# Early partial products for the gated column blocks, reloaded x tiles, reordered chunks and a larger slot pool

A Trainium2 kernel in Tile, reviewed for correctness before it was run.

## The reference

~~~python
import jax, jax.numpy as jnp
from jax import lax
import numpy as np
D_MODEL = 4096
BATCH = 1
SEQ = 256
DEPTH = 1
GRID_W = 64
CTX_LEN = 256
EXPAND = 2
MIX_W = EXPAND * D_MODEL
LRU_W = MIX_W // 2
POOL_W = MIX_W - LRU_W
LRU_HEADS = 16
LRU_HEAD_DIM = LRU_W // LRU_HEADS
CONV_W = 4
CONV_LEFT = 1
LRU_C = 8.0
POOL_WINDOWS = (2, 4, 8, 16)
POOL_GROUPS = len(POOL_WINDOWS)
POOL_GROUP_DIM = POOL_W // POOL_GROUPS
EPS = 1e-6
kernel_name = 'hybrid_rglru_pool_dit_block'
def rmsnorm(x, g):
    xf = x.astype(jnp.float32)
    y = xf * lax.rsqrt(jnp.mean(xf * xf, axis=-1, keepdims=True) + EPS) * g.astype(jnp.float32)
    return y.astype(x.dtype)
def modulate(h, shift, scale):
    return h * (1.0 + scale) + shift
def depthwise_conv(u, w, b):
    L = u.shape[1]
    up = jnp.pad(u, ((0, 0), (CONV_LEFT, CONV_W - 1 - CONV_LEFT), (0, 0)))
    y = b
    for k in range(CONV_W):
        y = y + up[:, k:k + L] * w[k]
    return y
def rglru_coeffs(u, lam, w_r, b_r, w_i, b_i):
    uf = u.astype(jnp.float32)
    Bn, L, _ = uf.shape
    uh = uf.reshape(Bn, L, LRU_HEADS, LRU_HEAD_DIM)
    r = jax.nn.sigmoid(jnp.einsum('blhi,hij->blhj', uh, w_r.astype(jnp.float32)).reshape(Bn, L, LRU_W) + b_r.astype(jnp.float32))
    i = jax.nn.sigmoid(jnp.einsum('blhi,hij->blhj', uh, w_i.astype(jnp.float32)).reshape(Bn, L, LRU_W) + b_i.astype(jnp.float32))
    log_a = (-LRU_C * jax.nn.softplus(-lam.astype(jnp.float32))) * r
    a = jnp.exp(log_a)
    b = jnp.sqrt(-jnp.expm1(2.0 * log_a)) * (i * uf)
    return a, b
def linear_scan(a, b, h0, reverse, return_seq):
    aT = jnp.swapaxes(a, 0, 1)
    bT = jnp.swapaxes(b, 0, 1)
    def step(h, ab):
        at, bt = ab
        h = at * h + bt
        return h, (h if return_seq else None)
    h_last, hs = lax.scan(step, h0, (aT, bT), reverse=reverse)
    return (jnp.swapaxes(hs, 0, 1) if return_seq else None), h_last
def rglru_branch(xa_lat, xa_ctx, conv_w, conv_b, lam, w_r, b_r, w_i, b_i, ctx_out):
    u_lat = depthwise_conv(xa_lat, conv_w, conv_b)
    u_ctx = depthwise_conv(xa_ctx, conv_w, conv_b)
    ys_lat, ys_ctx = [], []
    for d, reverse in enumerate((False, True)):
        a_c, b_c = rglru_coeffs(u_ctx, lam[d], w_r[d], b_r[d], w_i[d], b_i[d])
        h0 = jnp.zeros((u_ctx.shape[0], LRU_W), jnp.float32)
        hs_c, h_c = linear_scan(a_c, b_c, h0, reverse, ctx_out)
        a_l, b_l = rglru_coeffs(u_lat, lam[d], w_r[d], b_r[d], w_i[d], b_i[d])
        hs_l, _ = linear_scan(a_l, b_l, h_c, reverse, True)
        ys_lat.append(hs_l)
        ys_ctx.append(hs_c)
    y_lat = ys_lat[0] + ys_lat[1]
    y_ctx = (ys_ctx[0] + ys_ctx[1]) if ctx_out else None
    return y_lat, y_ctx
def centred_mean(v, w):
    L = v.shape[-2]
    left = w // 2
    right = w - 1 - left
    S = jnp.concatenate([jnp.zeros_like(v[..., :1, :]), lax.cumsum(v, axis=v.ndim - 2)], axis=-2)
    t = np.arange(L)
    lo = np.maximum(t - left, 0)
    hi = np.minimum(t + right, L - 1) + 1
    sums = jnp.take(S, jnp.asarray(hi), axis=-2) - jnp.take(S, jnp.asarray(lo), axis=-2)
    cnt = jnp.asarray((hi - lo).astype(np.float32))[:, None]
    return sums / cnt
def pool_branch(u, w_pool, b_pool, scale):
    uf = u.astype(jnp.float32)
    grp = uf.reshape(uf.shape[:-1] + (POOL_GROUPS, POOL_GROUP_DIM))
    outs = [centred_mean(grp[..., g, :], w) - grp[..., g, :] for g, w in enumerate(POOL_WINDOWS)]
    z = jnp.stack(outs, axis=-2)
    y = jnp.einsum('...gi,gij->...gj', z, w_pool.astype(jnp.float32)).reshape(uf.shape) + b_pool
    return y * scale
def layer(x, ctx, c, c_ctx, w_ada, b_ada, g_norm, w_in, conv_w, conv_b, lam,
          w_r, b_r, w_i, b_i, w_pool, b_pool, pool_scale, w_out, last):
    D = D_MODEL
    Bn, L, _ = x.shape
    rows = L // GRID_W
    ctx_out = not last
    mod = jax.nn.silu(c) @ w_ada + b_ada
    shift, scale, gate = jnp.split(mod, 3, axis=-1)
    h = modulate(rmsnorm(x, g_norm), shift[:, None], scale[:, None])
    proj = h @ w_in
    xa, xb, ga, gb = jnp.split(proj, [LRU_W, MIX_W, MIX_W + LRU_W], axis=-1)
    if ctx_out:
        mod_c = jax.nn.silu(c_ctx) @ w_ada + b_ada
        shift_c, scale_c, gate_c = jnp.split(mod_c, 3, axis=-1)
        hc = modulate(rmsnorm(ctx, g_norm), shift_c, scale_c)
        proj_c = hc @ w_in
    else:
        mod_c = jax.nn.silu(c_ctx) @ w_ada[:, :2 * D] + b_ada[:2 * D]
        shift_c, scale_c = jnp.split(mod_c, 2, axis=-1)
        hc = modulate(rmsnorm(ctx, g_norm), shift_c, scale_c)
        proj_c = hc @ w_in[:, :LRU_W]
    xa_c = proj_c[..., :LRU_W]
    ya, ya_c = rglru_branch(xa, xa_c, conv_w, conv_b, lam, w_r, b_r, w_i, b_i, ctx_out)
    yb = pool_branch(xb.reshape(Bn, rows, GRID_W, POOL_W), w_pool, b_pool, pool_scale).reshape(Bn, L, POOL_W)
    mixed = jnp.concatenate([ya * jax.nn.silu(ga.astype(jnp.float32)),
                             yb * jax.nn.silu(gb.astype(jnp.float32))], axis=-1).astype(x.dtype)
    x_new = (x + gate[:, None] * (mixed @ w_out)).astype(x.dtype)
    if ctx_out:
        _, xb_c, ga_c, gb_c = jnp.split(proj_c, [LRU_W, MIX_W, MIX_W + LRU_W], axis=-1)
        yb_c = pool_branch(xb_c, w_pool, b_pool, pool_scale)
        mixed_c = jnp.concatenate([ya_c * jax.nn.silu(ga_c.astype(jnp.float32)),
                                   yb_c * jax.nn.silu(gb_c.astype(jnp.float32))], axis=-1).astype(ctx.dtype)
        ctx_new = (ctx + gate_c * (mixed_c @ w_out)).astype(ctx.dtype)
    else:
        ctx_new = None
    return x_new, ctx_new
def setup_inputs(seed: int = 0) -> dict:
    key = jax.random.key(seed)
    ks = jax.random.split(key, 20)
    D = D_MODEL
    f32 = jnp.float32
    x = jax.random.normal(ks[0], (BATCH, SEQ, D), f32)
    c = jax.random.normal(ks[1], (BATCH, D), f32)
    ctx = jax.random.normal(ks[2], (BATCH, CTX_LEN, D), f32)
    c_ctx = jax.random.normal(ks[3], (D,), f32)
    w_ada = jax.random.normal(ks[4], (DEPTH, D, 3 * D), f32) * (0.5 * D ** -0.5)
    b_ada = 0.01 * jax.random.normal(ks[5], (DEPTH, 3 * D), f32)
    g_norm = 1.0 + 0.05 * jax.random.normal(ks[6], (DEPTH, D), f32)
    w_in = jax.random.normal(ks[7], (DEPTH, D, 2 * MIX_W), f32) * D ** -0.5
    conv_w = jax.random.normal(ks[8], (DEPTH, CONV_W, LRU_W), f32) * CONV_W ** -0.5
    conv_b = 0.01 * jax.random.normal(ks[9], (DEPTH, LRU_W), f32)
    a_target = jax.random.uniform(ks[10], (DEPTH, 2, LRU_W), f32, minval=0.9, maxval=0.999) ** (1.0 / LRU_C)
    lru_lambda = jnp.log(a_target) - jnp.log1p(-a_target)
    w_rgate = jax.random.normal(ks[11], (DEPTH, 2, LRU_HEADS, LRU_HEAD_DIM, LRU_HEAD_DIM), f32) * LRU_HEAD_DIM ** -0.5
    b_rgate = 0.01 * jax.random.normal(ks[12], (DEPTH, 2, LRU_W), f32)
    w_igate = jax.random.normal(ks[13], (DEPTH, 2, LRU_HEADS, LRU_HEAD_DIM, LRU_HEAD_DIM), f32) * LRU_HEAD_DIM ** -0.5
    b_igate = 0.01 * jax.random.normal(ks[14], (DEPTH, 2, LRU_W), f32)
    w_pool = jax.random.normal(ks[15], (DEPTH, POOL_GROUPS, POOL_GROUP_DIM, POOL_GROUP_DIM), f32) * POOL_GROUP_DIM ** -0.5
    b_pool = 0.01 * jax.random.normal(ks[16], (DEPTH, POOL_W), f32)
    pool_scale = 1.0 + 0.1 * jax.random.normal(ks[17], (DEPTH, POOL_W), f32)
    w_out = jax.random.normal(ks[18], (DEPTH, MIX_W, D), f32) * MIX_W ** -0.5
    g_final = 1.0 + 0.05 * jax.random.normal(ks[19], (D,), f32)
    return {'x': x, 'c': c, 'ctx': ctx, 'c_ctx': c_ctx, 'w_ada': w_ada, 'b_ada': b_ada,
            'g_norm': g_norm, 'w_in': w_in, 'conv_w': conv_w, 'conv_b': conv_b,
            'lru_lambda': lru_lambda, 'w_rgate': w_rgate, 'b_rgate': b_rgate,
            'w_igate': w_igate, 'b_igate': b_igate, 'w_pool': w_pool, 'b_pool': b_pool,
            'pool_scale': pool_scale, 'w_out': w_out, 'g_final': g_final}
def reference(x, c, ctx, c_ctx, w_ada, b_ada, g_norm, w_in, conv_w, conv_b, lru_lambda,
              w_rgate, b_rgate, w_igate, b_igate, w_pool, b_pool, pool_scale, w_out, g_final):
    for l in range(DEPTH):
        x, ctx = layer(x, ctx, c, c_ctx, w_ada[l], b_ada[l], g_norm[l], w_in[l], conv_w[l], conv_b[l],
                       lru_lambda[l], w_rgate[l], b_rgate[l], w_igate[l], b_igate[l],
                       w_pool[l], b_pool[l], pool_scale[l], w_out[l], last=(l == DEPTH - 1))
    return rmsnorm(x, g_final)
_drawn_inputs = setup_inputs
def setup_inputs(seed=0):
    import zlib
    import numpy as np
    out = dict(_drawn_inputs(seed))
    spreads = {}
    factors = {'b_ada': 2.9,
     'g_norm': 2.701,
     'conv_b': 4.109,
     'b_rgate': 64.0,
     'b_igate': 64.0,
     'b_pool': 8.0,
     'pool_scale': 4.641}
    for name, (base, spread) in spreads.items():
        noise = np.random.default_rng([zlib.crc32(name.encode()), seed]).standard_normal(out[name].shape)
        drawn = base * np.exp(spread * noise) if base else spread * noise
        out[name] = __import__('jax').numpy.asarray(drawn.astype(out[name].dtype))
    for name, factor in factors.items():
        out[name] = (out[name] * factor).astype(out[name].dtype)
    return out
~~~

## The kernel before

This version passed the check below.

~~~python
from contextlib import ExitStack
import concourse.bass as bass
import concourse.tile as tile
from concourse import mybir
from concourse._compat import with_exitstack
F32 = mybir.dt.float32
F32R = mybir.dt.float32r
AF = mybir.ActivationFunctionType
ALU = mybir.AluOpType
ADD, SUB, MUL = ALU.add, ALU.subtract, ALU.mult
P = 128
D = 4096
KT = D // P
T = 256
T2 = 2 * T
HEADS = 16
KEEP = 8
DELAY = 8
GATE3 = (0.08, 0.7)
GATE_FROM, GATE_END = 0.9, 0.99
SPILL_Y = 10
EPS = 1e-6
POOL_ADDS = 3
EARLY = 4
NPREP = 3
LAGS = (0, 2, 5, 7, 10)
LRU_SPAN = 91
RAWB, HIB, LOB = 6, 4, 3
LOOK = 4
LOOK_A = 2
X_STEP = 3
SHARES = (16, 4, 11, 3, 0, 0, 0, 0, 0, 0, 0, 0)
CHUNKS = (2, 2, 4, 4, 4, 4, 4, 4, 4)
W = 1024
_VEC = {}
_n = 0
for _name, _cnt in (("b_ada", 96), ("g_norm", 32), ("conv_w", 128), ("conv_b", 32),
                    ("lam", 64), ("b_r", 64), ("b_i", 64), ("b_pool", 32),
                    ("pool_scale", 32), ("g_final", 32)):
    _VEC[_name] = (_n, _cnt)
    _n += _cnt
NVEC = _n
def spread(main, side, lo=0.0, hi=1.0):
    out, done, n = [], 0, len(main)
    a, b = lo * n, hi * n
    for i, m in enumerate(main):
        out.append(m)
        want = min(len(side), max(0, int((i + 1 - a) / (b - a) * len(side) + 1e-9)))
        while done < want:
            out.append(side[done])
            done += 1
    return out + side[done:]
@with_exitstack
def block_kernel(ctx, tc, xc, cvec, vecs, consts, w_ss, w_gate, w_xa, w_lat, w_pool, w_rec, w_out, out):
    nc = tc.nc
    act, dve, pe = nc.scalar, nc.vector, nc.tensor
    cpool = ctx.enter_context(tc.tile_pool(name="consts", bufs=1))
    spool = ctx.enter_context(tc.tile_pool(name="slots", bufs=61))
    tpool = ctx.enter_context(tc.tile_pool(name="temps", bufs=14))
    dram = ctx.enter_context(tc.tile_pool(name="spill", bufs=1, space=bass.MemoryType.DRAM))
    rawp = ctx.enter_context(tc.tile_pool(name="raw", bufs=RAWB))
    hip = ctx.enter_context(tc.tile_pool(name="hi", bufs=HIB))
    lop = ctx.enter_context(tc.tile_pool(name="lo", bufs=LOB))
    ps_mm = ctx.enter_context(tc.tile_pool(name="ps_mm", bufs=4, space=bass.MemoryType.PSUM))
    ps_2 = ctx.enter_context(tc.tile_pool(name="ps_2", bufs=2, space=bass.MemoryType.PSUM))
    def slot(name, dt=F32):
        return spool.tile([P, 512], dt, name=name, tag="s")
    def temp(name, dt=F32):
        return tpool.tile([P, 512], dt, name=name, tag="t")
    def mm_tile():
        return ps_mm.tile([P, 512], F32, name="mm", tag="mm")
    def wide_tile():
        return ps_2.tile([P, 1024], F32, name="wide", tag="wide")
    def load_raw(src):
        t = rawp.tile([P, W], F32, name="raw", tag="raw")
        nc.sync.dma_start(out=t, in_=src)
        return t
    def load_w(src, eng=None):
        raw = load_raw(src)
        hi = hip.tile([P, W], F32R, name="hi", tag="hi")
        act.copy(out=hi, in_=raw)
        lo = lop.tile([P, W], F32R, name="lo", tag="lo")
        (eng or dve).tensor_tensor(out=lo, in0=raw, in1=hi.bitcast(F32), op=SUB)
        return hi, lo
    def run(events):
        queues = {}
        for kind, look in (("w", LOOK), ("a", LOOK_A)):
            queues[kind] = [[e for e in events if e[0] == kind], [], 0, look]
        for e in events:
            if e[0] == "s":
                e[1]()
                continue
            for kind in ("w", "a"):
                q = queues[kind]
                q[2] += e[0] == kind
                while len(q[1]) < min(len(q[0]), q[2] + q[3]):
                    n = q[0][len(q[1])]
                    q[1].append(load_w(n[1], n[3]) if kind == "w" else load_raw(n[1]))
            q = queues[e[0]]
            r, q[1][q[2] - 1] = q[1][q[2] - 1], None
            e[2](r)
    def W_(src, f, eng=None):
        return ("w", src, f, eng)
    def A_(src, f):
        return ("a", src, f)
    def S_(f):
        return ("s", f)
    def split(hi, lo, src):
        act.copy(out=hi, in_=src)
        dve.tensor_tensor(out=lo, in0=src, in1=hi.bitcast(F32), op=SUB)
    cst = cpool.tile([P, 276], F32, name="cst")
    nc.sync.dma_start(out=cst, in_=consts)
    ident = cst[:, 0:4]
    sel = cst[:, 4:20].rearrange("p (v m) -> p v m", v=4)
    inv_cnt = cst[:, 20:276].rearrange("p (g t) -> p g t", g=4)
    sc = temp("sc")[:, 0:2 * KT].rearrange("p (k v) -> p k v", v=2)
    nc.sync.dma_start(out=sc, in_=cvec)
    vec = cpool.tile([P, NVEC], F32, name="vec")
    ones = cpool.tile([P, P], F32, name="ones")
    nc.gpsimd.memset(ones, 1.0)
    def vcol(name, i):
        o = _VEC[name][0] + i
        return vec[:, o:o + 1]
    def vrange(name, a, b):
        o = _VEC[name][0]
        return vec[:, o + a:o + b]
    sig = temp("sig")[:, 0:2 * KT].rearrange("p (k v) -> p k v", v=2)
    act.activation(out=sig, in_=sc, func=AF.Sigmoid)
    sc6 = cpool.tile([P, KT, 6], F32, name="sc6")
    nc.gpsimd.memset(sc6, 0.0)
    dve.tensor_tensor(out=sc6[:, :, 2:4], in0=sc, in1=sig, op=MUL)
    act.activation(out=sig, in_=sig, func=AF.Sqrt)
    def rstd_of(ps, r, v, s):
        dve.tensor_scalar(out=v, in0=ps, scalar1=1.0 / D, scalar2=EPS, op0=MUL, op1=ADD)
        act.activation(out=s, in_=v, func=AF.Sqrt)
        dve.reciprocal(out=r, in_=s)
        dve.tensor_tensor(out=v, in0=v, in1=r, op=MUL)
        dve.tensor_tensor(out=v, in0=v, in1=r, op=MUL)
        dve.scalar_tensor_tensor(out=r, in0=v, scalar=-3.0, in1=r, op0=ADD, op1=MUL)
    colA = cpool.tile([P, KT, 2], F32, name="colA")
    colB = cpool.tile([P, KT, 2], F32, name="colB")
    gate = cpool.tile([P, KT], F32, name="gate")
    b1, gn, gf = vrange("b_ada", 32, 64), vrange("g_norm", 0, 32), vrange("g_final", 0, 32)
    NC = len(CHUNKS)
    chunk_kt, ss_base, xa_base = [], [0], [0]
    k0 = 0
    for n in CHUNKS:
        chunk_kt.append((k0, n))
        k0 += n
        ss_base.append(ss_base[-1] + n * 8)
        xa_base.append(xa_base[-1] + n * 4)
    def take_rows(rows_ps, nv, width):
        rb = temp("rows")
        act.copy(out=rb[0:nv, :width], in_=rows_ps[0:nv, :width])
        return rb
    def to_cols(rb, nv, width, dst):
        cols = mm_tile()
        nb = width // P
        for b in range(nb):
            pe.matmul(out=cols[:, nv * b:nv * b + nv], lhsT=rb[0:nv, b * P:(b + 1) * P], rhs=ident[0:nv, 0:nv],
                      start=True, stop=True)
        dst(cols[:, 0:nv * nb].rearrange("p (b v) -> p b v", v=nv))
    def finish_mod(c, shift, scale):
        k0, n = chunk_kt[c]
        def b3(ap):
            return ap.unsqueeze(2).broadcast_to([P, n, 2])
        A, B = colA[:, k0:k0 + n, :], colB[:, k0:k0 + n, :]
        dve.tensor_tensor(out=B, in0=shift, in1=b3(vrange("b_ada", k0, k0 + n)), op=ADD)
        dve.tensor_tensor(out=A, in0=scale, in1=b3(b1[:, k0:k0 + n]), op=ADD)
        dve.tensor_tensor(out=A, in0=A, in1=b3(gn[:, k0:k0 + n]), op=MUL)
    def accumulate(raw, j, width, k, accs, nv, part, fins, first, last):
        seg = raw[:, j * width:(j + 1) * width]
        for v in range(nv):
            s = sc6[:, k, 2 + v:3 + v]
            if first:
                dve.tensor_scalar(out=accs[v][:, :width], in0=seg, scalar1=s, scalar2=None, op0=MUL)
            elif not last:
                dve.scalar_tensor_tensor(out=accs[v][:, :width], in0=seg, scalar=s, in1=accs[v][:, :width],
                                         op0=MUL, op1=ADD)
            else:
                for h in range(width // part):
                    fin = temp("fin")
                    cut = slice(h * part, (h + 1) * part)
                    dve.scalar_tensor_tensor(out=fin[:, :part], in0=seg[:, cut], scalar=s, in1=accs[v][:, cut],
                                             op0=MUL, op1=ADD)
                    fins[h, v] = fin
    def ada_units(c):
        k0, n = chunk_kt[c]
        part = n * P
        width = 2 * part
        per = W // width
        nt = KT // per
        shared = [i for i in range(nt) if (i + 1) * SHARES[c] // nt > i * SHARES[c] // nt]
        own = [i for i in range(nt) if i not in shared]
        total = len(shared) * per * 2 + (4 if own else 0)
        st = {"n": 0}
        def product(lhsT, rhs):
            if st["n"] == 0:
                st["rows"] = mm_tile()
            pe.matmul(out=st["rows"][0:4, :part], lhsT=lhsT, rhs=rhs, start=(st["n"] == 0), stop=(st["n"] == total - 1))
            st["n"] += 1
        def unit(i):
            def f(raw):
                for j in range(per):
                    k = i * per + j
                    if i in shared:
                        for h in range(2):
                            o = j * width + h * part
                            product(sc6[:, k, 2 - 2 * h:6 - 2 * h], raw[:, o:o + part])
                        continue
                    first = i == own[0] and j == 0
                    if first:
                        st["accs"] = [wide_tile(), wide_tile()]
                        st["fin"] = {}
                    accumulate(raw, j, width, k, st["accs"], 2, part, st["fin"], first, i == own[-1] and j == per - 1)
            return A_(w_ss[ss_base[c] + i], f)
        def rows():
            for m in range(4 if own else 0):
                product(sel[:, m, :], st["fin"][m // 2, m % 2][:, :part])
            st["rb"] = take_rows(st["rows"], 4, part)
        def cols():
            to_cols(st["rb"], 4, part, lambda cols: finish_mod(c, cols[:, :, 0:2], cols[:, :, 2:4]))
        return [unit(i) for i in range(nt)], S_(rows), S_(cols)
    def gate_units(grp):
        st = {}
        def unit(k):
            def f(raw):
                if k == 0:
                    st["accs"] = [wide_tile()]
                    st["fin"] = {}
                accumulate(raw, 0, W, k, st["accs"], 1, 512, st["fin"], k == 0, k == KT - 1)
            return A_(w_gate[grp, k], f)
        def rows():
            r = mm_tile()
            for h in range(2):
                pe.matmul(out=r[0:2, :], lhsT=sel[:, h, 0:2], rhs=st["fin"][h, 0], start=(h == 0), stop=(h == 1))
            st["rb"] = take_rows(r, 2, 512)
        def cols():
            o = grp * 8
            def dst(cols):
                g = gate[:, o:o + 8].rearrange("p (h b) -> p b h", h=2)
                bias = vrange("b_ada", 64 + o, 64 + o + 8).rearrange("p (h b) -> p b h", h=2)
                dve.tensor_tensor(out=g, in0=cols, in1=bias, op=ADD)
            to_cols(st["rb"], 2, 512, dst)
        return [unit(k) for k in range(KT)], S_(rows), S_(cols)
    hT = [None] * KT
    hc = [None] * KT
    def prep_h(k):
        def f():
            x = xt[k]
            if k >= CHUNKS[0]:
                dve.tensor_tensor(out=x, in0=x, in1=rstd, op=MUL)
            for v in range(2):
                xs = x[:, v * T:(v + 1) * T]
                act.activation(out=xs, in_=xs, func=AF.Identity, scale=colA[:, k, v:v + 1], bias=colB[:, k, v:v + 1])
            hi, lo = temp("hhi", F32R), temp("hlo", F32R)
            split(hi, lo, x)
            hc[k] = (hi, lo)
        return S_(f)
    def keep_h(k):
        def f():
            hi, lo = hc[k]
            t = slot("hT", F32R)
            act.copy(out=t[:, 0:T], in_=hi.bitcast(F32)[:, 0:T])
            act.copy(out=t[:, T:T2], in_=lo.bitcast(F32)[:, 0:T])
            hT[k] = t
            hc[k] = None
        return S_(f)
    acc = [None] * 32
    xa_sp = [None] * (2 * KEEP) + [dram.tile([P, 512], F32, name=f"xa_sp{o}") for o in range(2 * KEEP, 32)]
    ya_sp = [dram.tile([P, 512], F32, name=f"ya_sp{h}") for h in range(HEADS)]
    def xa_units(c):
        k0, n = chunk_kt[c]
        per = W // n // P
        def unit(i):
            def f(w):
                hi, lo = (t.rearrange("p (k m) -> p k m", k=n) for t in w)
                for j in range(per):
                    o = i * per + j
                    ps = mm_tile()
                    for k in range(n):
                        a, b = hc[k0 + k]
                        wh, wl = hi[:, k, j * P:(j + 1) * P], lo[:, k, j * P:(j + 1) * P]
                        pe.matmul(out=ps, lhsT=wh, rhs=a, start=(k == 0), stop=False)
                        pe.matmul(out=ps, lhsT=wh, rhs=b, start=False, stop=False)
                        pe.matmul(out=ps, lhsT=wl, rhs=a, start=False, stop=(k == n - 1))
                    if c == 0:
                        acc[o] = slot("acc")
                        act.copy(out=acc[o], in_=ps)
                    elif c < NC - 1 and o % 4 < POOL_ADDS:
                        part = temp("part")
                        act.copy(out=part, in_=ps)
                        nc.gpsimd.tensor_tensor(out=acc[o], in0=acc[o], in1=part, op=ADD)
                    else:
                        dve.tensor_tensor(out=acc[o], in0=ps, in1=acc[o], op=ADD)
                    if c == NC - 1 and o >= 2 * KEEP:
                        nc.sync.dma_start(out=xa_sp[o], in_=acc[o])
                        acc[o] = None
            return W_(w_xa[xa_base[c] + i], f, nc.gpsimd)
        return [unit(i) for i in range(32 // per)]
    s_neg = cpool.tile([P, 64], F32, name="s_neg")
    s_half = cpool.tile([P, 64], F32, name="s_half")
    def softplus():
        lam = vrange("lam", 0, 64)
        wk = temp("spw")
        neg, ab, sp, sn, q, q2, p = (wk[:, i * 64:(i + 1) * 64] for i in range(7))
        dve.tensor_scalar(out=neg, in0=lam, scalar1=-1.0, scalar2=None, op0=MUL)
        dve.tensor_tensor(out=ab, in0=lam, in1=neg, op=ALU.max)
        act.activation(out=sp, in_=ab, func=AF.Sigmoid)
        act.activation(out=sn, in_=ab, func=AF.Sigmoid, scale=-1.0)
        dve.scalar_tensor_tensor(out=q, in0=sp, scalar=2.0, in1=sn, op0=MUL, op1=ADD)
        dve.reciprocal(out=q, in_=q)
        dve.tensor_tensor(out=q, in0=q, in1=sn, op=MUL)
        dve.tensor_tensor(out=q2, in0=q, in1=q, op=MUL)
        dve.tensor_scalar(out=p, in0=q2, scalar1=2.0 / 19, scalar2=2.0 / 17, op0=MUL, op1=ADD)
        for m in (15, 13, 11, 9, 7, 5, 3, 1):
            dve.tensor_tensor(out=p, in0=p, in1=q2, op=MUL)
            dve.tensor_scalar(out=p, in0=p, scalar1=2.0 / m, scalar2=None, op0=ADD)
        dve.tensor_tensor(out=p, in0=p, in1=q, op=MUL)
        dve.tensor_scalar(out=neg, in0=neg, scalar1=0.0, scalar2=None, op0=ALU.max)
        dve.tensor_tensor(out=p, in0=p, in1=neg, op=ADD)
        dve.tensor_scalar(out=s_neg, in0=p, scalar1=-8.0, scalar2=None, op0=MUL)
        dve.tensor_scalar(out=s_half, in0=p, scalar1=4.0, scalar2=None, op0=MUL)
    ada = [ada_units(c) for c in range(NC)] + [([],)]
    xt = []
    first = ada[0][0] + list(ada[0][1:])
    def first_unit():
        e = first.pop(0)
        if e[0] == "s":
            e[1]()
        else:
            e[2](load_raw(e[1]))
    for k in range(KT):
        t = slot("x")
        nc.sync.dma_start(out=t, in_=xc[k])
        xt.append(t)
        if k == 0:
            ssq = temp("ssq")
            act.activation(out=ssq, in_=t, func=AF.Square)
        else:
            sq = temp("sq")
            act.activation(out=sq, in_=t, func=AF.Square)
            dve.tensor_tensor(out=ssq, in0=ssq, in1=sq, op=ADD)
        if k == 1:
            nc.sync.dma_start(out=vec, in_=vecs)
            dve.tensor_scalar(out=b1, in0=b1, scalar1=1.0, scalar2=None, op0=ADD)
            dve.tensor_scalar(out=gn, in0=gn, scalar1=-0.5, scalar2=None, op0=MUL)
            dve.tensor_scalar(out=gf, in0=gf, scalar1=-0.5, scalar2=None, op0=MUL)
        if k % X_STEP == X_STEP - 1 and len(first) > 2:
            first_unit()
    stat = mm_tile()
    pe.matmul(out=stat, lhsT=ones, rhs=ssq, start=True, stop=True)
    rstd = slot("rstd")
    rstd_of(stat, rstd, temp("v"), temp("s"))
    for k in range(CHUNKS[0]):
        dve.tensor_tensor(out=xt[k], in0=xt[k], in1=rstd, op=MUL)
    while first:
        first_unit()
    events = [prep_h(k) for k in range(CHUNKS[0])]
    early = 0
    for c in range(NC):
        main = xa_units(c)
        if c + 1 < NC:
            k1, n1 = chunk_kt[c + 1]
            preps = [prep_h(k) for k in range(k1, k1 + n1)]
            au, ar, ac = ada[c + 1]
            au = au[early:]
            nxt = ada[c + 2][0]
            cut = len(nxt) // EARLY
            lag = [nxt[cut * LAGS[i] // 10:cut * LAGS[i + 1] // 10] for i in range(4)]
            keeps = [keep_h(k) for k in range(chunk_kt[c][0], k1)]
            events += spread(main, au + lag[0] + [ar] + lag[1] + [ac] + lag[2] + preps[:NPREP] + lag[3]) + keeps + preps[NPREP:]
            early = cut
        else:
            events += main + [keep_h(k) for k in range(chunk_kt[c][0], KT)]
        if c == 1:
            events.append(S_(softplus))
    def lru_pieces(h):
        st = {}
        def conv(j):
            def f():
                if j == 0:
                    st["u"], st["hi"], st["lo"], st["ya"] = [], [], [], slot("ya")
                ct = 2 * h + j
                x = acc[ct]
                if x is None:
                    x = slot("xa")
                    nc.sync.dma_start(out=x, in_=xa_sp[ct])
                u = temp("u")
                act.activation(out=u, in_=x, func=AF.Identity, scale=vcol("conv_w", 32 + ct), bias=vcol("conv_b", ct))
                x3 = x.rearrange("p (s t) -> p s t", s=2)
                u3 = u.rearrange("p (s t) -> p s t", s=2)
                for tap, dst, src in ((0, slice(1, T), slice(0, T - 1)),
                                      (2, slice(0, T - 1), slice(1, T)),
                                      (3, slice(0, T - 2), slice(2, T))):
                    dve.scalar_tensor_tensor(out=u3[:, :, dst], in0=x3[:, :, src], scalar=vcol("conv_w", tap * 32 + ct),
                                             in1=u3[:, :, dst], op0=MUL, op1=ADD)
                hi, lo = temp("uhi", F32R), temp("ulo", F32R)
                split(hi, lo, u)
                st["u"].append(u)
                st["hi"].append(hi)
                st["lo"].append(lo)
            return S_(f)
        def gates(d):
            def f(w):
                wh, wl = (t.rearrange("p (g k m) -> p g k m", g=2, k=2) for t in w)
                st["ps"] = []
                for jo in range(2):
                    ps = wide_tile()
                    m = slice(jo * P, (jo + 1) * P)
                    for g in range(2):
                        o = ps[:, g * 512:(g + 1) * 512]
                        for k in range(2):
                            pe.matmul(out=o, lhsT=wh[:, g, k, m], rhs=st["hi"][k], start=(k == 0), stop=False)
                            pe.matmul(out=o, lhsT=wh[:, g, k, m], rhs=st["lo"][k], start=False, stop=False)
                            pe.matmul(out=o, lhsT=wl[:, g, k, m], rhs=st["hi"][k], start=False, stop=(k == 1))
                    st["ps"].append(ps)
            return W_(w_rec[h, d], f)
        def sigm(d, jo):
            def f():
                if jo == 0:
                    st["r"], st["i"], st["t"] = [], [], []
                ps = st["ps"][jo]
                col = d * 32 + 2 * h + jo
                r, i = temp("r"), temp("i")
                act.activation(out=r, in_=ps[:, 0:512], func=AF.Sigmoid, bias=vcol("b_r", col))
                act.activation(out=i, in_=ps[:, 512:1024], func=AF.Sigmoid, bias=vcol("b_i", col))
                dve.tensor_tensor(out=i, in0=i, in1=st["u"][jo], op=MUL)
                st["r"].append(r)
                st["i"].append(i)
            return S_(f)
        def expo(d):
            def f():
                for jo in range(2):
                    col = d * 32 + 2 * h + jo
                    t, r = temp("t"), st["r"][jo]
                    st["t"].append(t)
                    act.activation(out=t, in_=r, func=AF.Tanh, scale=s_half[:, col:col + 1])
                for jo in range(2):
                    col = d * 32 + 2 * h + jo
                    r = st["r"][jo]
                    act.activation(out=r, in_=r, func=AF.Exp, scale=s_neg[:, col:col + 1])
            return S_(f)
        def root(d):
            def f():
                for t in st["t"]:
                    act.activation(out=t, in_=t, func=AF.Sqrt)
            return S_(f)
        def scan(d, jo):
            def f():
                a, b, y = st["r"][jo], st["i"][jo], st["t"][jo]
                dst = st["ya"][:, jo * T:(jo + 1) * T]
                dve.scalar_tensor_tensor(out=y, in0=a, scalar=1.0, in1=y, op0=ADD, op1=MUL)
                dve.tensor_tensor(out=b, in0=b, in1=y, op=MUL)
                if d == 0:
                    dve.tensor_tensor_scan(out=y[:, T:T2], data0=a[:, T:T2], data1=b[:, T:T2], initial=0.0,
                                           op0=MUL, op1=ADD)
                    dve.tensor_tensor_scan(out=dst, data0=a[:, 0:T], data1=b[:, 0:T],
                                           initial=y[:, T2 - 1:T2], op0=MUL, op1=ADD)
                else:
                    dve.tensor_tensor_scan(out=y[:, ::-1], data0=a[:, ::-1], data1=b[:, ::-1], initial=0.0,
                                           op0=MUL, op1=ADD)
                    dve.tensor_tensor(out=dst, in0=dst, in1=y[:, 0:T], op=ADD)
                    if jo == 1:
                        nc.sync.dma_start(out=ya_sp[h], in_=st["ya"])
            return S_(f)
        def post(d):
            return [sigm(d, 0), sigm(d, 1), expo(d), root(d), scan(d, 0), scan(d, 1)]
        return [conv(0), conv(1)], [gates(0)] + post(0) + [gates(1)], post(1)
    def fold(ps, dst):
        tmp = temp("fold")
        act.copy(out=tmp[:, 0:T], in_=ps[:, T:T2])
        a, b = ps[:, 0:T], tmp[:, 0:T]
        if len(dst.shape) == 3:
            a = a.rearrange("p (r t) -> p r t", r=4)
            b = b.rearrange("p (r t) -> p r t", r=4)
        dve.tensor_tensor(out=dst, in0=a, in1=b, op=ADD)
    def block_units(srcs, rhs, evac):
        st = {}
        ng = len(srcs)
        def unit(i):
            def f(w):
                if i == 0:
                    st["ps"] = [mm_tile(), mm_tile()]
                hi, lo = (t.rearrange("p (k m) -> p k m", k=4) for t in w)
                for j in range(2):
                    ps = st["ps"][j]
                    for k in range(4):
                        a = rhs[4 * i + k]
                        first = i == 0 and k == 0
                        last = i == ng - 1 and k == 3
                        m = slice(j * P, (j + 1) * P)
                        pe.matmul(out=ps, lhsT=hi[:, k, m], rhs=a, start=first, stop=False)
                        pe.matmul(out=ps[:, 0:T], lhsT=lo[:, k, m], rhs=a[:, 0:T], start=False, stop=last)
                    if i == ng - 1:
                        evac(j, ps)
            return W_(srcs[i], f)
        return [unit(i) for i in range(ng)]
    yb = [None] * 16
    ya = [None] * 16
    pads = []
    def make_pads():
        for i in range(2):
            p = slot("pad")[:, 0:320].rearrange("p (r t) -> p r t", r=4)
            nc.gpsimd.memset(p, 0.0)
            pads.append(p)
    def pool_units(g):
        units = []
        z = [None] * 8
        win = 2 << g
        def evac_x(ct):
            def f(j, ps):
                pad = pads[j]
                mid = pad[:, :, 8:72]
                fold(ps, mid)
                cur, n, step = pad, 80, 1
                while step < win:
                    nxt = slot("pl")[:, 0:320].rearrange("p (r t) -> p r t", r=4)
                    n -= step
                    dve.tensor_tensor(out=nxt[:, :, 0:n], in0=cur[:, :, 0:n], in1=cur[:, :, step:step + n], op=ADD)
                    cur = nxt
                    step *= 2
                zf = slot("zf")[:, 0:T].rearrange("p (r t) -> p r t", r=4)
                o = 8 - win // 2
                cnt = inv_cnt[:, g:g + 1, :].broadcast_to([P, 4, 64])
                dve.tensor_tensor(out=zf, in0=cur[:, :, o:o + 64], in1=cnt, op=MUL)
                dve.tensor_tensor(out=zf, in0=zf, in1=mid, op=SUB)
                zz = slot("z", F32R)
                split(zz[:, 0:T], zz[:, T:T2], zf.rearrange("p r t -> p (r t)"))
                z[ct + j] = zz
            return f
        def evac_y(blk):
            def f(j, ps):
                ct = g * 8 + blk * 2 + j
                if j == 0:
                    yb[ct // 2] = slot("yb")
                dst = yb[ct // 2][:, j * T:(j + 1) * T]
                fold(ps, dst)
                dve.tensor_scalar(out=dst, in0=dst, scalar1=vcol("b_pool", ct), scalar2=vcol("pool_scale", ct),
                                  op0=ADD, op1=MUL)
            return f
        for blk in range(4):
            units += block_units([w_lat[g * 4 + blk, i] for i in range(8)], hT, evac_x(2 * blk))
        prods = []
        for blk in range(4):
            prods += block_units([w_pool[g, blk, i] for i in range(2)], z, evac_y(blk))
        return units, prods
    def gated_units(base, ymix, spilled):
        units = []
        def evac(blk):
            def f(j, ps):
                if j == 0 and spilled is not None:
                    ymix[blk] = slot("ya2") if blk < 12 else temp("ya3")
                    nc.sync.dma_start(out=ymix[blk], in_=spilled[blk])
                v, s = temp("gv"), temp("gs")
                fold(ps, v[:, 0:T])
                act.activation(out=s[:, 0:T], in_=v[:, 0:T], func=AF.Sigmoid)
                dst = ymix[blk][:, j * T:(j + 1) * T]
                dve.tensor_tensor(out=v[:, 0:T], in0=v[:, 0:T], in1=s[:, 0:T], op=MUL)
                dve.tensor_tensor(out=dst, in0=dst, in1=v[:, 0:T], op=MUL)
            return f
        for blk in range(16):
            units += block_units([w_lat[base + blk, i] for i in range(8)], hT, evac(blk))
        return units
    main, late = [], []
    for g in range(4):
        units, prods = pool_units(g)
        main += units[:DELAY] + late + units[DELAY:]
        late = prods
    units = gated_units(16, yb, None)
    main += units[:DELAY] + late + units[DELAY:] + gated_units(32, ya, ya_sp)
    rec = []
    prev = []
    for h in range(HEADS):
        conv, mid, post = lru_pieces(h)
        rec += conv + prev + mid
        prev = post
    rec += prev
    events.append(S_(make_pads))
    events += rec[:2]
    both = spread(main, rec[2:], 0.0, LRU_SPAN / 100)
    gu, gr, gc = gate_units(0)
    both = spread(both, gu, GATE_FROM, GATE_END)
    events += both[:-4] + [gr] + both[-4:-1] + [gc] + both[-1:]
    mix = [None] * 64
    def make_mix(n):
        def f():
            src = (yb + ya)[n]
            for j in range(2):
                t = slot("mix", F32R) if n < 30 else temp("mix2", F32R)
                split(t[:, 0:T], t[:, T:T2], src[:, j * T:(j + 1) * T])
                mix[2 * n + j] = t
        return S_(f)
    sums = {}
    ys = []
    y_sp = [dram.tile([P, 512], F32, name=f"y_sp{b}") for b in range(SPILL_Y)]
    def out_evac(blk):
        def f(j, ps):
            ct = 2 * blk + j
            if j == 0:
                xr = temp("xr")
                nc.sync.dma_start(out=xr.rearrange("p (k t) -> p k t", k=2),
                                  in_=xc[ct:ct + 2, :, 0:T].rearrange("k p t -> p k t"))
                ys.append(xr)
            y = ys[blk][:, j * T:(j + 1) * T]
            v = temp("ov")[:, 0:T]
            fold(ps, v)
            dve.scalar_tensor_tensor(out=y, in0=v, scalar=gate[:, ct:ct + 1], in1=y, op0=MUL, op1=ADD)
            if ct == 0:
                sums["s"] = temp("ssum")[:, 0:T]
                act.activation(out=sums["s"], in_=y, func=AF.Square)
            else:
                act.activation(out=v, in_=y, func=AF.Square)
                if ct < 30:
                    dve.tensor_tensor(out=sums["s"], in0=sums["s"], in1=v, op=ADD)
                else:
                    sums[ct] = v
            act.activation(out=y, in_=y, func=AF.Identity, scale=gf[:, ct:ct + 1])
            if j == 1 and blk < SPILL_Y:
                nc.sync.dma_start(out=y_sp[blk], in_=ys[blk])
        return f
    def warm_sqrt():
        t = temp("warm")[:, 0:1]
        act.activation(out=t, in_=ones[:, 0:1], func=AF.Sqrt)
    events += [make_mix(n) for n in range(4)] + [S_(warm_sqrt)]
    main = [block_units([w_out[blk, i] for i in range(16)], mix, out_evac(blk)) for blk in range(16)]
    pair = [u for two in zip(main[0], main[1]) for u in two]
    main = spread(pair, [make_mix(n) for n in range(4, 32)], 0.0, 28 / 32) + [u for m in main[2:] for u in m]
    side, held = [], []
    for grp in range(1, 4):
        gu, gr, gc = gate_units(grp)
        side += gu[:2] + held[:1] + gu[2:4] + held[1:] + gu[4:]
        held = [gr, gc]
    side += held
    events += spread(main, side, GATE3[0], GATE3[1])
    run(events)
    for blk in range(SPILL_Y):
        ys[blk] = slot("y")
        nc.sync.dma_start(out=ys[blk], in_=y_sp[blk])
    stat = mm_tile()
    for i, part in enumerate((sums["s"], sums[30], sums[31])):
        pe.matmul(out=stat[:, 0:T], lhsT=ones, rhs=part, start=(i == 0), stop=(i == 2))
    rf = temp("rf")[:, 0:T]
    rstd_of(stat[:, 0:T], rf, temp("v")[:, 0:T], temp("s")[:, 0:T])
    for blk in range(16):
        y = ys[blk].rearrange("p (k t) -> p k t", k=2)
        dve.tensor_tensor(out=y, in0=y, in1=rf.unsqueeze(1).broadcast_to([P, 2, T]), op=MUL)
        nc.sync.dma_start(out=out[2 * blk:2 * blk + 2].rearrange("k p t -> p k t"), in_=y)
def _cols(v):
    import numpy as np
    return np.ascontiguousarray(np.asarray(v).reshape(-1, P).T)
def _tiles(w, kt, cols):
    import numpy as np
    k, n = w.shape
    return w.reshape(k // (kt * P), kt, P, n // cols, cols).transpose(3, 0, 2, 1, 4)
def layout(i):
    import numpy as np
    a = {k: np.asarray(v) for k, v in i.items()}
    x, ctx = a["x"][0], a["ctx"][0]
    xc = np.concatenate([x.T.reshape(KT, P, T), ctx.T.reshape(KT, P, T)], axis=2)
    cvec = np.stack([_cols(a["c"][0]), _cols(a["c_ctx"])], axis=2)
    vecs = np.concatenate([_cols(a["b_ada"][0]), _cols(a["g_norm"][0]), _cols(a["conv_w"][0]), _cols(a["conv_b"][0]),
                           _cols(a["lru_lambda"][0]), _cols(a["b_rgate"][0]), _cols(a["b_igate"][0]),
                           _cols(a["b_pool"][0]), _cols(a["pool_scale"][0]), _cols(a["g_final"])], axis=1)
    consts = np.zeros((P, 276), np.float32)
    for v in range(4):
        consts[v, v] = 1.0
        consts[:, 4 + 5 * v] = 1.0
    t = np.arange(64)
    for g in range(4):
        w = 2 << g
        lo = np.maximum(t - w // 2, 0)
        hi = np.minimum(t + w - 1 - w // 2, 63) + 1
        consts[:, 20 + g * 64:20 + (g + 1) * 64] = (np.float32(1.0) / (hi - lo).astype(np.float32))[None, :]
    w_ada, w_in, w_o = a["w_ada"][0], a["w_in"][0], a["w_out"][0]
    ss, xa = [], []
    k0 = 0
    for n in CHUNKS:
        c0, c1 = k0 * P, (k0 + n) * P
        wd = n * P
        s = np.stack([w_ada[:, c0:c1], w_ada[:, D + c0:D + c1]], axis=1)
        per = W // (2 * wd)
        ss.append(s.reshape(KT // per, per, P, 2 * wd).transpose(0, 2, 1, 3).reshape(-1, P, W))
        xa.append(_tiles(w_in[c0:c1, 0:D], n, W // n).reshape(-1, P, W))
        k0 += n
    w_ss = np.concatenate(ss)
    w_xa = np.concatenate(xa)
    w_gate = np.ascontiguousarray(w_ada[:, 2 * D:].reshape(KT, P, 4, W).transpose(2, 0, 1, 3))
    lat = np.empty((48, 8, P, W), np.float32)
    for n, (c0, c1) in enumerate(((D, 2 * D), (3 * D, 4 * D), (2 * D, 3 * D))):
        lat[n * 16:(n + 1) * 16] = _tiles(w_in[:, c0:c1], 4, 256).reshape(16, 8, P, W)
    pool = np.stack([_tiles(a["w_pool"][0, g], 4, 256).reshape(4, 2, P, W) for g in range(4)])
    rec = np.stack([a["w_rgate"][0], a["w_igate"][0]], axis=2)
    rec = np.ascontiguousarray(rec.reshape(2, 16, 2, 2, P, 256).transpose(1, 0, 4, 2, 3, 5)).reshape(16, 2, P, W)
    wo = np.concatenate([w_o[D:], w_o[:D]], axis=0)
    wo = np.ascontiguousarray(_tiles(wo, 4, 256)).reshape(16, 16, P, W)
    r = dict(xc=xc, cvec=cvec, vecs=vecs, consts=consts, w_ss=w_ss, w_gate=w_gate, w_xa=w_xa, w_lat=lat,
             w_pool=pool, w_rec=rec, w_out=wo)
    return {k: np.ascontiguousarray(v) for k, v in r.items()}
def kernel(**inputs):
    import numpy as np
    import concourse.bacc as bacc
    from concourse.bass_utils import run_bass_kernel_spmd
    nc = bacc.Bacc("TRN2", target_bir_lowering=False, num_devices=1)
    arrays, args = {}, []
    for name, a in layout(inputs).items():
        arrays["in_" + name] = a
        args.append(nc.dram_tensor("in_" + name, a.shape, mybir.dt.from_np(a.dtype), kind="ExternalInput").ap())
    out = nc.dram_tensor("out_0", (KT, P, T), F32, kind="ExternalOutput").ap()
    with tile.TileContext(nc) as tc:
        block_kernel(tc, *args, out)
    r = run_bass_kernel_spmd(nc, [arrays], core_ids=[0])
    y = np.asarray(r.results[0]["out_0"])
    return np.ascontiguousarray(y.reshape(D, T).T).reshape(1, T, D)
~~~

## The change

While only the first two k-tiles of h exist, the kernel now also multiplies them into 28 of the gate column blocks. It spills those partial sums to DRAM, then adds them back when the blocks are finished from the remaining 30 k-tiles. To make room, x tiles beyond the first two chunks are dropped after the statistics pass and reloaded one chunk ahead, and the DMA scratch is shrunk so that the slot pool grows from 61 to 68. Chunk sizes, shared ada products and the place of softplus are retuned to balance the engines around the new work.

~~~diff
--- before.py
+++ after.py
@@ -27,11 +27,14 @@
 LRU_SPAN = 91
 RAWB, HIB, LOB = 6, 4, 3
 LOOK = 4
 LOOK_A = 2
-X_STEP = 3
-SHARES = (16, 4, 11, 3, 0, 0, 0, 0, 0, 0, 0, 0)
-CHUNKS = (2, 2, 4, 4, 4, 4, 4, 4, 4)
+X_STEP = 2
+SHARES = (16, 4, 2, 1, 1, 1, 1, 1, 0)
+CHUNKS = (2, 4, 4, 4, 4, 4, 4, 4, 2)
+AHEAD = 28
+AHEAD_FROM = 48 - AHEAD
+SPILLS = 7
 W = 1024
 _VEC = {}
 _n = 0
 for _name, _cnt in (("b_ada", 96), ("g_norm", 32), ("conv_w", 128), ("conv_b", 32),
@@ -50,13 +53,13 @@
             out.append(side[done])
             done += 1
     return out + side[done:]
 @with_exitstack
-def block_kernel(ctx, tc, xc, cvec, vecs, consts, w_ss, w_gate, w_xa, w_lat, w_pool, w_rec, w_out, out):
+def block_kernel(ctx, tc, xc, cvec, vecs, consts, w_ss, w_gate, w_xa, w_lat0, w_lat2, w_lat, w_pool, w_rec, w_out, out):
     nc = tc.nc
     act, dve, pe = nc.scalar, nc.vector, nc.tensor
     cpool = ctx.enter_context(tc.tile_pool(name="consts", bufs=1))
-    spool = ctx.enter_context(tc.tile_pool(name="slots", bufs=61))
+    spool = ctx.enter_context(tc.tile_pool(name="slots", bufs=68))
     tpool = ctx.enter_context(tc.tile_pool(name="temps", bufs=14))
     dram = ctx.enter_context(tc.tile_pool(name="spill", bufs=1, space=bass.MemoryType.DRAM))
     rawp = ctx.enter_context(tc.tile_pool(name="raw", bufs=RAWB))
     hip = ctx.enter_context(tc.tile_pool(name="hi", bufs=HIB))
@@ -71,16 +74,17 @@
         return ps_mm.tile([P, 512], F32, name="mm", tag="mm")
     def wide_tile():
         return ps_2.tile([P, 1024], F32, name="wide", tag="wide")
     def load_raw(src):
-        t = rawp.tile([P, W], F32, name="raw", tag="raw")
+        t = rawp.tile([P, W], F32, name="raw", tag="raw")[:, :src.shape[-1]]
         nc.sync.dma_start(out=t, in_=src)
         return t
     def load_w(src, eng=None):
         raw = load_raw(src)
-        hi = hip.tile([P, W], F32R, name="hi", tag="hi")
+        width = src.shape[-1]
+        hi = hip.tile([P, W], F32R, name="hi", tag="hi")[:, :width]
         act.copy(out=hi, in_=raw)
-        lo = lop.tile([P, W], F32R, name="lo", tag="lo")
+        lo = lop.tile([P, W], F32R, name="lo", tag="lo")[:, :width]
         (eng or dve).tensor_tensor(out=lo, in0=raw, in1=hi.bitcast(F32), op=SUB)
         return hi, lo
     def run(events):
         queues = {}
@@ -248,15 +252,21 @@
     def prep_h(k):
         def f():
             x = xt[k]
             if k >= CHUNKS[0]:
-                dve.tensor_tensor(out=x, in0=x, in1=rstd, op=MUL)
+                tc.keep_in_program_order(dve.tensor_tensor(out=x, in0=x, in1=rstd, op=MUL))
             for v in range(2):
                 xs = x[:, v * T:(v + 1) * T]
                 act.activation(out=xs, in_=xs, func=AF.Identity, scale=colA[:, k, v:v + 1], bias=colB[:, k, v:v + 1])
             hi, lo = temp("hhi", F32R), temp("hlo", F32R)
             split(hi, lo, x)
             hc[k] = (hi, lo)
+            xt[k] = None
+        return S_(f)
+    def load_x(k):
+        def f():
+            xt[k] = slot("x")
+            nc.sync.dma_start(out=xt[k], in_=xc[k])
         return S_(f)
     def keep_h(k):
         def f():
             hi, lo = hc[k]
@@ -297,8 +307,33 @@
                         nc.sync.dma_start(out=xa_sp[o], in_=acc[o])
                         acc[o] = None
             return W_(w_xa[xa_base[c] + i], f, nc.gpsimd)
         return [unit(i) for i in range(32 // per)]
+    ahead = [None] * AHEAD
+    ahead_sp = [dram.tile([P, 512], F32, name=f"ahead{b}") for b in range(AHEAD)]
+    def ahead_units():
+        def unit(i):
+            def f(w):
+                hi, lo = (t.rearrange("p (b k m) -> p b k m", b=2, k=2) for t in w)
+                for b in range(2):
+                    blk = 2 * i + b
+                    ahead[blk] = slot("ahead")
+                    for j in range(2):
+                        ps = mm_tile()[:, 0:T]
+                        m = slice(j * P, (j + 1) * P)
+                        for k in range(2):
+                            hh, hl = (t[:, 0:T] for t in hc[k])
+                            pe.matmul(out=ps, lhsT=hi[:, b, k, m], rhs=hh, start=(k == 0), stop=False)
+                            pe.matmul(out=ps, lhsT=hi[:, b, k, m], rhs=hl, start=False, stop=False)
+                            pe.matmul(out=ps, lhsT=lo[:, b, k, m], rhs=hh, start=False, stop=(k == 1))
+                        act.copy(out=ahead[blk][:, j * T:(j + 1) * T], in_=ps)
+            return W_(w_lat0[i], f, nc.gpsimd)
+        return [unit(i) for i in range(AHEAD // 2)]
+    def spill_ahead(blk):
+        def f():
+            nc.sync.dma_start(out=ahead_sp[blk], in_=ahead[blk])
+            ahead[blk] = None
+        return S_(f)
     s_neg = cpool.tile([P, 64], F32, name="s_neg")
     s_half = cpool.tile([P, 64], F32, name="s_half")
     def softplus():
         lam = vrange("lam", 0, 64)
@@ -332,9 +367,9 @@
             e[2](load_raw(e[1]))
     for k in range(KT):
         t = slot("x")
         nc.sync.dma_start(out=t, in_=xc[k])
-        xt.append(t)
+        xt.append(t if k < CHUNKS[0] + CHUNKS[1] else None)
         if k == 0:
             ssq = temp("ssq")
             act.activation(out=ssq, in_=t, func=AF.Square)
         else:
@@ -359,23 +394,29 @@
     events = [prep_h(k) for k in range(CHUNKS[0])]
     early = 0
     for c in range(NC):
         main = xa_units(c)
+        if c == 0:
+            main = spread(main, ahead_units())
+        if c == NC - 1:
+            events.append(S_(softplus))
         if c + 1 < NC:
             k1, n1 = chunk_kt[c + 1]
             preps = [prep_h(k) for k in range(k1, k1 + n1)]
             au, ar, ac = ada[c + 1]
             au = au[early:]
             nxt = ada[c + 2][0]
-            cut = len(nxt) // EARLY
+            cut = len(nxt) // (EARLY if c > 0 else 2 * EARLY)
             lag = [nxt[cut * LAGS[i] // 10:cut * LAGS[i + 1] // 10] for i in range(4)]
             keeps = [keep_h(k) for k in range(chunk_kt[c][0], k1)]
+            if c > 0:
+                side = [spill_ahead(b) for b in range((c - 1) * SPILLS, min(AHEAD, c * SPILLS))]
+                main = spread(main, side, 0.0, 0.6)
+                events += [load_x(k) for k in range(k1, k1 + n1)]
             events += spread(main, au + lag[0] + [ar] + lag[1] + [ac] + lag[2] + preps[:NPREP] + lag[3]) + keeps + preps[NPREP:]
             early = cut
         else:
             events += main + [keep_h(k) for k in range(chunk_kt[c][0], KT)]
-        if c == 1:
-            events.append(S_(softplus))
     def lru_pieces(h):
         st = {}
         def conv(j):
             def f():
@@ -474,22 +515,25 @@
         if len(dst.shape) == 3:
             a = a.rearrange("p (r t) -> p r t", r=4)
             b = b.rearrange("p (r t) -> p r t", r=4)
         dve.tensor_tensor(out=dst, in0=a, in1=b, op=ADD)
-    def block_units(srcs, rhs, evac):
+    def block_units(srcs, rhs, evac, k0=0):
         st = {}
         ng = len(srcs)
+        n0 = srcs[0].shape[-1] // 256
         def unit(i):
             def f(w):
                 if i == 0:
                     st["ps"] = [mm_tile(), mm_tile()]
-                hi, lo = (t.rearrange("p (k m) -> p k m", k=4) for t in w)
+                n = n0 if i == 0 else 4
+                base = k0 + (n0 + 4 * (i - 1) if i else 0)
+                hi, lo = (t.rearrange("p (k m) -> p k m", k=n) for t in w)
                 for j in range(2):
                     ps = st["ps"][j]
-                    for k in range(4):
-                        a = rhs[4 * i + k]
+                    for k in range(n):
+                        a = rhs[base + k]
                         first = i == 0 and k == 0
-                        last = i == ng - 1 and k == 3
+                        last = i == ng - 1 and k == n - 1
                         m = slice(j * P, (j + 1) * P)
                         pe.matmul(out=ps, lhsT=hi[:, k, m], rhs=a, start=first, stop=False)
                         pe.matmul(out=ps[:, 0:T], lhsT=lo[:, k, m], rhs=a[:, 0:T], start=False, stop=last)
                     if i == ng - 1:
@@ -546,22 +590,36 @@
             prods += block_units([w_pool[g, blk, i] for i in range(2)], z, evac_y(blk))
         return units, prods
     def gated_units(base, ymix, spilled):
         units = []
+        early = {}
+        def fetch(blk):
+            def f():
+                early[blk] = temp("early")
+                nc.sync.dma_start(out=early[blk], in_=ahead_sp[base + blk - AHEAD_FROM])
+            return S_(f)
         def evac(blk):
             def f(j, ps):
                 if j == 0 and spilled is not None:
                     ymix[blk] = slot("ya2") if blk < 12 else temp("ya3")
                     nc.sync.dma_start(out=ymix[blk], in_=spilled[blk])
                 v, s = temp("gv"), temp("gs")
                 fold(ps, v[:, 0:T])
+                if blk in early:
+                    dve.tensor_tensor(out=v[:, 0:T], in0=v[:, 0:T], in1=early[blk][:, j * T:(j + 1) * T], op=ADD)
                 act.activation(out=s[:, 0:T], in_=v[:, 0:T], func=AF.Sigmoid)
                 dst = ymix[blk][:, j * T:(j + 1) * T]
                 dve.tensor_tensor(out=v[:, 0:T], in0=v[:, 0:T], in1=s[:, 0:T], op=MUL)
                 dve.tensor_tensor(out=dst, in0=dst, in1=v[:, 0:T], op=MUL)
             return f
         for blk in range(16):
-            units += block_units([w_lat[base + blk, i] for i in range(8)], hT, evac(blk))
+            e = base + blk - AHEAD_FROM
+            if e < 0:
+                units += block_units([w_lat[base + blk, i] for i in range(8)], hT, evac(blk))
+            else:
+                srcs = [w_lat2[e]] + [w_lat[base + blk, i] for i in range(1, 8)]
+                u = block_units(srcs, hT, evac(blk), 2)
+                units += u[:4] + [fetch(blk)] + u[4:]
         return units
     main, late = [], []
     for g in range(4):
         units, prods = pool_units(g)
@@ -688,21 +746,24 @@
     w_gate = np.ascontiguousarray(w_ada[:, 2 * D:].reshape(KT, P, 4, W).transpose(2, 0, 1, 3))
     lat = np.empty((48, 8, P, W), np.float32)
     for n, (c0, c1) in enumerate(((D, 2 * D), (3 * D, 4 * D), (2 * D, 3 * D))):
         lat[n * 16:(n + 1) * 16] = _tiles(w_in[:, c0:c1], 4, 256).reshape(16, 8, P, W)
+    ahead = lat[AHEAD_FROM:, 0].reshape(AHEAD, P, 4, 256)
+    lat0 = ahead[:, :, 0:2].reshape(AHEAD // 2, 2, P, 512).transpose(0, 2, 1, 3).reshape(AHEAD // 2, P, W)
+    lat2 = ahead[:, :, 2:4].reshape(AHEAD, P, 512)
     pool = np.stack([_tiles(a["w_pool"][0, g], 4, 256).reshape(4, 2, P, W) for g in range(4)])
     rec = np.stack([a["w_rgate"][0], a["w_igate"][0]], axis=2)
     rec = np.ascontiguousarray(rec.reshape(2, 16, 2, 2, P, 256).transpose(1, 0, 4, 2, 3, 5)).reshape(16, 2, P, W)
     wo = np.concatenate([w_o[D:], w_o[:D]], axis=0)
     wo = np.ascontiguousarray(_tiles(wo, 4, 256)).reshape(16, 16, P, W)
-    r = dict(xc=xc, cvec=cvec, vecs=vecs, consts=consts, w_ss=w_ss, w_gate=w_gate, w_xa=w_xa, w_lat=lat,
+    r = dict(xc=xc, cvec=cvec, vecs=vecs, consts=consts, w_ss=w_ss, w_gate=w_gate, w_xa=w_xa, w_lat0=lat0, w_lat2=lat2, w_lat=lat,
              w_pool=pool, w_rec=rec, w_out=wo)
     return {k: np.ascontiguousarray(v) for k, v in r.items()}
 def kernel(**inputs):
     import numpy as np
     import concourse.bacc as bacc
     from concourse.bass_utils import run_bass_kernel_spmd
-    nc = bacc.Bacc("TRN2", target_bir_lowering=False, num_devices=1)
+    nc = bacc.Bacc("TRN2", target_bir_lowering=False, num_devices=1, dynamic_dma_scratch_size=1024)
     arrays, args = {}, []
     for name, a in layout(inputs).items():
         arrays["in_" + name] = a
         args.append(nc.dram_tensor("in_" + name, a.shape, mybir.dt.from_np(a.dtype), kind="ExternalInput").ap())
~~~

## The check

The check is the build for the chip, then a run in the instruction-level simulator with its race detector on. The run must end, and the outputs must be finite and agree with the reference within bounds. The ways it can end:

A. it passes
B. a data race: two accesses to the same memory (SBUF, PSUM or DRAM) that nothing orders, a PSUM bank conflict among them
C. a semaphore race: a wait that different increments can meet, or an increment or clear that is not ordered with a wait and can change what the wait sees
D. deadlock or hang: instructions wait on each other for ever, whether the build finds the cycle, the simulator stops, or the run times out
E. NaN or inf turns up in an output or on the way
F. wrong values: finite, but they differ from the reference by more than the check allows
G. a read of memory that was never written or still holds another tile's data, or an access out of bounds
H. the build refuses the kernel: no space, an operand or instruction that the hardware rules do not allow, or a check of the builder such as low-precision accumulation
I. the chip stops the program with an error

## The review, before the run

**SBUF space.** Per partition:
- slots: 68 × 2048 = 139264
- temps: 14 × 2048 = 28672
- raw, hi and lo: 24576 + 16384 + 12288
- constants: about 5856

The sum is about 227040. The Trainium skill's SBUF page gives 224 KiB (229376) active, less a 16 KiB descriptor carveout. With `dynamic_dma_scratch_size=1024` the limit becomes about 228,200, so about 1,200 bytes remain. Every DMA is issued on `nc.sync`, so no software descriptor ring is needed.

**Slots, in program order.**
- After the statistics pass: x2..x5, `rstd`, and x0, x1 until their prep.
- Chunk 0 adds 32 `acc` and 28 `ahead`: 1 + 4 + 60 = 65. Three preps free x tiles before the two `keep_h` slots, leaving 63 after prep 5.
- Chunk 1 first runs four `load_x`: 67 of 68, the peak. Seven spills then free slots; the chunk ends at 1 + 32 + 21 + 6 = 60.
- Later chunks stay at or below 64. Chunk 7 ends at 32 + 30 = 62 after `rstd` dies, and chunk 8 spills 16 `acc`.
- Later phases use the same slots as before, with seven spare.

**Temps, 14.**
- Chunks of four hold 8 for `hc`, plus 6 for three preps, then one `part` for o = 30. That is 15 in program order. `keep_h` and the matmuls of o = 30 and 31 do not need that `part`, so they can run first and free tiles. The old schedule had the same shape.
- In the gated phase `early` adds one tile from unit 4 to unit 7 of a block. The recurrence peaks at 12 between `expo` and `scan`. With `early`, `fold` and `gv` that is 15, but `root` and `scan` allocate nothing and release six.
- `ya3` (4) plus `early`, evacuation temps and gate `fin` stays below 14; the recurrence ends earlier, at 0.91 of main.

**Spill ordering.** `ahead_sp[blk]` is written by `spill_ahead` in chunks 1 to 4 (7 × 4 = 28) and read by `fetch` long afterwards through the same DRAM tile. Tile orders the two, as it does for `xa_sp`. Head h finishes near main index 25.5(h+1); its `ya_sp` is read near 308 + 9h. For h = 15 that is about 405 against 443, so the read stays later.

**Indices and layout.**
- `lat0` packs (b k m) per partition, matching `"p (b k m) -> p b k m"`.
- `lat2` is 512 wide, so `n0 = 2`; with `k0 = 2` unit 0 covers k 2..3 and unit i starts at 4i. Other callers give `n0 = 4` and base 4i.
- `base + blk - AHEAD_FROM` runs 0..11, then 12..27.
- The argument order matches the dictionary.
- `CHUNKS` sums to 32. `SHARES` has nine entries, and `ada[9][0]` is the empty sentinel.

**Numerics.** The early block sums hi·hi, hi·lo and lo·hi over the latent half, the same three products that `fold` combines. `hc[0]` and `hc[1]` live until `keep_h`, after all ahead units. Reloaded x is raw, and `prep_h` multiplies by `rstd` for k ≥ 2. `softplus` still precedes the recurrence.

**PSUM.** Each ahead product takes its own bank with `start=(k == 0)`. ScalarE evacuates it; GpSimd, which the PSUM page bars from PSUM, only touches SBUF parts. At most one bank is held by `rows`, leaving three.

**Partial tiles.** `raw`, `hi` and `lo` are sliced to the source width everywhere, so the unwritten half is not read.

**Least trust.** `tc.keep_in_program_order(...)` is the place to doubt. If it held back every engine, the look-ahead `lo` writes, which wait for later matmuls (LOOK 4 against LOB 3), could lock. If it orders only VectorE, nothing before it needs later work: look-ahead `lo` tiles in these chunks go to `nc.gpsimd`, and VectorE look-ahead starts only after the last prep.

Chances: A 0.81, B 0.02, C 0.01, D 0.07, E 0.01, F 0.02, G 0.02, H 0.03, I 0.01.

Forecast: A

## The result

The version passed the check. It also gave the right result on a Trainium2 chip.

## Why

**Space.** The pools need 68 × 2048 for slots, 14 × 2048 for temps, 53248 for raw, hi and lo, and about 5856 for constants: 227040 bytes per partition. The SBUF page of the Trainium skill gives 229376 active bytes. If `dynamic_dma_scratch_size=1024` counts bytes per partition, there are about 228,200, so about 1,200 remain. With the former 16 KiB carveout there would be about 212,800, and 68 slots would not fit (not run). The old 61 slots came to 212704, just inside it.

**Slots in flight.** The tightest point in code order is the start of chunk 1. `rstd`, 32 `acc`, 28 `ahead` and two `hT` make 63, and four `load_x` bring it to 67 of 68. Each `load_x` can therefore get its slot without waiting for code that comes later. Seven spills then bring the count to 60 at the end of the chunk, and no later chunk exceeds 64.

**The spill and its reader.** `spill_ahead` covers `range((c - 1) * SPILLS, min(AHEAD, c * SPILLS))` for c = 1 to 7. Seven per chunk writes all 28 by chunk 4. `fetch` reads the same DRAM tiles only in the gated units, so every read has an earlier write for Tile to order it after. With `SPILLS = 3` only 21 would be written, and `fetch` would read seven DRAM tiles never written (not run).

**Which k-tiles are counted.** `ahead_units` multiplies k 0 and 1. The later half uses `block_units(srcs, hT, evac(blk), 2)`: unit 0 covers k 2 and 3, and unit i starts at 2 + 2 + 4(i − 1) = 4i. Together they cover 0 to 31 once. Without the last argument, unit 0 would pair the weights of k 2 and 3 with `hT[0]` and `hT[1]`, every later unit would be two tiles off, and finite wrong values would follow (not run). `lat0` is packed in the order that `"p (b k m) -> p b k m"` reads, and `lat2` takes the other two k-tiles of the same blocks.

**Same arithmetic.** An early block sums hi·hi, hi·lo and lo·hi over the latent half, in one bank for each of its two column tiles. The full block forms the same three products, and `fold` adds its halves. `early[blk]` is added before the sigmoid, where the full sum belongs.

**Reloaded x.** Only x0 and x1 are scaled in place before the chunks. `prep_h` multiplies every other tile by `rstd`, so a raw reload from `xc[k]` is what it expects.

**Temps.** Two places reach 15 of 14 in code order. In chunks 1 to 5, `part` for o = 30 comes after eight `hc` tiles and six from three preps; the matmuls and `keep_h` copies that free `hc` do not need `part`. In the gated phase an evacuation can fall between `expo` and `scan` with `early` held; `root` and `scan` allocate no temp and release six. Both need the scheduler to move ready work ahead. The passing earlier version already needed that at the first place; the second is new.

**Partial tiles.** `[:, :src.shape[-1]]` and `[:, :width]` keep every read of a 512-wide load inside the written half.

**Not settled.** What `tc.keep_in_program_order` does is shown nowhere. The pass shows that it caused no cycle here, not that it is needed. No timing is shown, so whether the early products help is open.

## On a chip

The simulator does not settle how the real descriptor generators behave with the shrunken scratch; the DMA page says HWDGE has no descriptor ring in SBUF, and the code issues every DMA through `nc.sync`. The run on a Trainium2 chip came out right, which closes that for this run; repeated runs and speed rest on nothing shown.

## The review in hindsight

The forecast of A was right. What decided it was counting resources in code order: 67 of 68 slots after the first four `load_x`, about 1,200 bytes of SBUF left, 28 spills before any `fetch`, and k-tiles 0 to 31 covered once.

The review also found both places where temps reach 15 of 14. It closed each by asking whether the work that frees tiles needs one itself, which is the right test.

One step stayed open. On `tc.keep_in_program_order` it argued "If it orders only VectorE, nothing before it needs later work". No line shown fixes what the call orders, so this was a conditional and not a closed point. The supporting fact was sound: the units looked ahead to before the last prep, `ahead_units` included, pass `nc.gpsimd` for `lo`. The review said openly that this place deserved the least trust.

## What to carry to other kernels

When a product over k is split into an early part and a late part, check that the two index ranges cover each k-tile once, and that each host-side repacking matches the rearrange that reads it. When tiles are spilled to make room, count the writes against every later read over all trips, and count slots in code order at the fullest point. If a count exceeds the pool by one, look at what frees a tile: that work must need no further tile of the same tag, must not depend on the blocked instruction, and must be free to move ahead. Before shrinking a reserved area, check what in the kernel uses it; here that would be DMAs issued from GpSimd, and there are none.
